# A change to a kernel

A Trainium2 kernel in raw Bass. Each change is traced through the code before it is run; then its result is given, and at the end why.

## The inputs

From the reference program:

~~~python
D_MODEL = 1024
BATCH = 1
SEQ = 256
DEPTH = 2
MEM_LEN = 256
EPS = 1e-6
MIX_WIDTH = D_MODEL
GROUP_WIDTH = MIX_WIDTH // 4
GLA_HEADS = 4
GLA_DV = GROUP_WIDTH // GLA_HEADS
GLA_DK = GLA_DV // 2
GLA_RANK = 16
GLA_TAU = 16.0
GLA_CHUNK = 64
POOL_WINDOWS = (2, 4, 8, 16)
POOL_GROUPS = len(POOL_WINDOWS)
POOL_CG = GROUP_WIDTH // POOL_GROUPS
DSA_HEADS = 4
DSA_DH = GROUP_WIDTH // DSA_HEADS
IDX_HEADS = 8
IDX_DIM = 32
DSA_TOPK_MAX = 256
DSA_QBLOCK = 128
SGU_GROUPS = 4
SGU_CHUNK = 128
SGU_CG = GROUP_WIDTH // SGU_GROUPS
REL_BUCKETS = 32
REL_MAX_DIST = 128
XA_HEADS = 4
XA_DH = 64
D_FF = 2816
N_EXPERTS = 8
TOP_K = 2
D_FF_EXPERT = 3584
IN_SPLITS = (
    GLA_HEADS * GLA_DK, GLA_HEADS * GLA_DK, GROUP_WIDTH, GROUP_WIDTH, GLA_RANK,
    GROUP_WIDTH,
    GROUP_WIDTH, GROUP_WIDTH, GROUP_WIDTH, IDX_HEADS * IDX_DIM, IDX_DIM, IDX_HEADS,
    2 * GROUP_WIDTH,
)
IN_WIDTH = sum(IN_SPLITS)
kernel_name = 'hybrid_parallel_group_block'
F32 = jnp.float32
~~~

The reference program's inputs, by name, type and shape:

~~~text
x: float32 [1, 256, 1024]
mem: float32 [1, 256, 1024]
rel_bias: float32 [32, 4]
final_norm: float32 [1024]
norm_mix: float32 [2, 1024]
w_in: float32 [2, 1024, 2616]
gla_wa2: float32 [2, 16, 128]
gla_ba: float32 [2, 128]
gla_norm: float32 [2, 256]
pool_w: float32 [2, 4, 64, 64]
pool_b: float32 [2, 4, 64]
pool_scale: float32 [2, 256]
sgu_ln_g: float32 [2, 256]
sgu_ln_b: float32 [2, 256]
sgu_w: float32 [2, 4, 128, 128]
sgu_b: float32 [2, 4, 128]
w_out: float32 [2, 1024, 1024]
norm_xa: float32 [2, 1024]
norm_mem: float32 [2, 1024]
xa_wq: float32 [2, 1024, 256]
xa_wkv: float32 [2, 1024, 512]
xa_wo: float32 [2, 256, 1024]
norm_ffn: float32 [2, 1024]
ffn_w1: float32 [1, 1024, 2816]
ffn_w3: float32 [1, 1024, 2816]
ffn_w2: float32 [1, 2816, 1024]
router: float32 [1, 1024, 8]
moe_w1: float32 [1, 8, 1024, 3584]
moe_w3: float32 [1, 8, 1024, 3584]
moe_w2: float32 [1, 8, 3584, 1024]
~~~

## The kernel

This version passes the check below. Parts that the changes do not touch are left out, as marked.

~~~python
import math
from contextlib import ExitStack
import numpy as np
import concourse.bass as bass
from concourse import mybir
P = 128
F32 = mybir.dt.float32
F32R = mybir.dt.float32r
I32 = mybir.dt.int32
U8 = mybir.dt.uint8
ALU = mybir.AluOpType
ACT = mybir.ActivationFunctionType
AX = mybir.AxisListType.X
SEQ, D, DEPTH, MEM = 256, 1024, 2, 256
TT = SEQ // P
KT = D // P
GW = 256
EPS = 1e-6
HEADS = 4
GLA_DK, GLA_DV, GLA_RANK, CHUNK = 32, 64, 16, 64
IDX_HEADS, IDX_DIM, TOPK = 8, 32, 64
# ... lines 22 to 24 left out
N_EXP, FE, FF = 8, 3584, 2816
BUCKETS, MAX_DIST = 32, 128
IN_W = 2616
RING = 7
LAYER_TURNS = 5
JOB_TURNS = 3
FC = 512
# ... lines 32 to 42 left out
UNIT_OF = {x: u for u, x in enumerate(JOB_UNITS)}
CUTS = [(u, *cut) for u in range(len(JOB_UNITS))
        for cut in (((0, 1024), (1024, 2048), (2048, 4096)) if u < 2 else ((0, 2048), (2048, 4096)))]
JOB_PIECES = len(CUTS)
LAST = {u: i for i, (u, _, _) in enumerate(CUTS)}
FFN_TILES = (4, 3, 3, 3, 3, 3, 3)
FFN_PIECES = [x for f in range(FF // P) for x in ((1, f), (3, f), (2, f - 1)) if x[1] >= 0] + [(2, FF // P - 1)]
FFN_EARLY = 2
# ... lines 51 to 74 stand in the diff
        for u, (kind, d, part) in enumerate(JOB_UNITS):
            c0 = FC * d
            if kind == "out":
                out[e, u] = rows_on_partitions(inputs["moe_w2"][0, e, c0:c0 + FC, :]).reshape(P, 4096)
            else:
                r0 = D // 2 * part
                both = [inputs[name][0, e, r0:r0 + D // 2, c0:c0 + FC] for name in ("moe_w1", "moe_w3")]
                out[e, u] = rows_on_partitions(np.concatenate(both, axis=1)).reshape(P, 4096)
# ... lines 83 to 98 left out
def place(u, first=False):
    if first and u < RING:
        return SLOTS[u], 0
    return SLOTS[(u - len(EXTRA)) % RING], (u - len(EXTRA)) // RING
def unit_end(*unit, first=False):
    return place(UNIT_OF[unit], first)
def on(eng, x):
    return x if isinstance(x, int) else eng.snap(x)
AHEAD = 2
# ... lines 108 to 114 stand in the diff
WOUT_ORDER = (1, 0, 3, 2)
# ... lines 116 to 129 stand in the diff
def shape_constants():
    c = np.zeros((P, CONST_W), np.float32)
    r = np.arange(P)
    s = np.arange(256)
    def put(name, v):
        c[:, CONST[name][0]:CONST[name][1]] = v
    put("ident", np.eye(P))
    put("vis", np.where(s[None, :] <= P + r[:, None], 0.0, NEG))
    put("reset", np.where(s % CHUNK == 0, 0.0, 1.0)[None, :])
    put("bd", (r[:, None] // GLA_DK == s[None, :] // GLA_DV))
    put("tril", r[None, :] <= r[:, None])
    inv = np.zeros((P, 2, 256), np.float32)
    for g, w in enumerate(WINDOWS):
        inv[64 * (g % 2):64 * (g % 2) + 64, g // 2, :] = 1.0 / np.minimum(s + 1, w).astype(np.float32)
    put("inv", inv.reshape(P, 512))
    put("before", r[:, None] < r[None, :])
    put("ones", 1.0)
# ... lines 147 to 152 stand in the diff
    n = np.maximum(255 - np.arange(384), 0)
    exact = BUCKETS // 2
    nf = np.maximum(n, 1).astype(np.float32)
    large = exact + (np.log(nf / np.float32(exact)) / np.float32(math.log(MAX_DIST / exact))
                     * np.float32(BUCKETS - exact)).astype(np.int32)
    bucket = np.where(n < exact, n, np.minimum(large, BUCKETS - 1))
    onehot = (np.arange(BUCKETS)[:, None] == bucket[None, :]).astype(np.float32)
    flip = np.ascontiguousarray(np.eye(P, dtype=np.float32)[::-1])
    return c, gla, onehot, flip
def build(nc, A, out):
    ctx = ExitStack()
    with ctx:
        def sb(name, shape, dt=F32):
            return ctx.enter_context(nc.sbuf_tensor(name, shape, dt))
        def sem(name):
            return ctx.enter_context(nc.semaphore(name))
        ring_at = (nc.sbuf_base + 31) // 32 * 32
        ring = sb("ring", [P, RING, 4096])
# ... lines 171 to 178 left out
        xnT = sb("xnT", [P, KT, SEQ])
# ... lines 180 to 182 left out
        qidx = sb("qidx", [P, 1024])
# ... lines 184 to 226 left out
        s_act = nc.alloc_sbuf_tensor_at("s_act", [P, 4, 4, SMALL], F32, offset=bias_at, align_bytes=32)
        r2_at = nc.sbuf_base
        r2 = sb("r2", [P, 2048])
# ... lines 230 to 236 stand in the diff
        wis = sb("wis", [P, TT, IDX_HEADS])
        score_at = nc.sbuf_base
# ... lines 239 to 243 left out
        zeros = sb("zeros", [P, GW])
# ... lines 245 to 252 left out
        def cc(name, a=0, b=None):
            lo, hi = CONST[name]
            return cst[:, lo + a:hi if b is None else lo + b]
        ident = cc("ident")
        ps = [ctx.enter_context(nc.psum_tensor(f"bank{i}", [P, 512], F32)) for i in range(8)]
        def v3(t, a, b, x):
            return t[:, a:b].rearrange("p (x y) -> p x y", x=x)
        def job_no(j):
            return nc.s_assert_within(j, 2, MAX_JOBS - 2, skip_runtime_bounds_check_because="a last job follows it")
        def xT(kt, bank0=0):
            return ps[bank0 + kt // 2][:, 256 * (kt % 2):256 * (kt % 2) + 256]
# ... lines 264 to 271 left out
        rel = v3(r2, 0, 2048, 8)
        qbd = r2[:, 0:1024].rearrange("p (t h i) -> p t h i", t=2, h=4)
# ... lines 274 to 280 stand in the diff
        lgm = [xnT[:, 0:2, :].rearrange("p k (x y) -> p (k x) y", x=2), xnT[:, 4:8, :]]
        prb = lgm
        pT_mix = [v3(glab, 0, 512, 4), v3(qidx, 0, 1024, 8)]
        prx = [v3(r2, 0, 1024, 4), v3(r2, 1024, 2048, 4)]
        pT_x = [v3(qidx, 0, 1024, 8), v3(gla, 0, 1024, 8)]
# ... lines 286 to 290 left out
        f_sum = v3(wsT[:, :, :].rearrange("p a b -> p (a b)"), 0, 512, 2)
        xnf = xnT[:, :, :].rearrange("p k m -> p (k m)")
        j_sil = memT[:, 4:8, :].rearrange("p a b -> p (a b)")
        j_act = nc.alloc_sbuf_tensor_at("j_act", [P, 2 * FC], F32, offset=cst_at + 4 * CONST["vis"][0], align_bytes=32)
# ... lines 295 to 301 stand in the diff
        ss, rms, rs = st[:, 0:2], st[:, 2:4], st[:, 4:6]
        s_mx, s_sum, s_rec = st[:, 8:16], st[:, 16:24], st[:, 24:32]
# ... lines 304 to 307 left out
        names = """loaded_h loaded_mem loaded_cst loaded_const loaded_prow loaded_par bias_row bias_rows
            bias_hank stored v_chain a_chain
            g_chain bias_ps hank_ps bias_done h_upd rms_ready diag_ready rows0_ps xT_ps xT_v xT_a
            par_free zeroed wkv_scaled pcol_ps pcol_done wsm_done ws_ps ws_done la_ready ls_ready b_ready
# ... lines 312 to 318 stand in the diff
        arrived_extra = [sem(f"arrived_extra{x}") for x in range(len(EXTRA))]
        slot_free = [sem(f"slot_free{i}") for i in range(RING)]
# ... lines 321 to 327 stand in the diff
        block = ctx.enter_context(nc.Block())
        def chain(eng, s):
            n = [0]
            def link(ins):
                n[0] += 1
                ins.then_inc(s, 1)
                eng.wait_ge(s, n[0])
# ... lines 335 to 338 left out
        def rows(ap, n):
# ... lines 340 to 366 left out
        def _(sp):
            sp.dma_start(h[:, 0, :], A["x"][0, 0:P, :]).then_inc(S["loaded_h"], 16)
            sp.dma_start(h[:, 1, :], A["x"][0, P:SEQ, :]).then_inc(S["loaded_h"], 16)
            sp.dma_start(ident, consts[:, 0:P]).then_inc(S["loaded_cst"], 16)
            sp.dma_start(cst[:, P:CONST_W], consts[:, P:CONST_W]).then_inc(S["loaded_cst"], 16)
            for layer in range(DEPTH):
                lay = bass.ds(layer, 1)
# ... lines 374 to 383 left out
                sp.dma_start(prow[R_SB:R_SB + 4, :], A["sgu_b"][lay].rearrange("e g t -> (e g) t"))\
                  .then_inc(S["loaded_prow"], 16)
                def packed(name, *at):
                    lo, hi = PACKED[name, *at]
                    return A["packed"][lo:hi].rearrange("(p n) -> p n", p=P)
                def unit(t, s, dst, src):
# ... lines 390 to 401 stand in the diff
                            sp.dma_start(pwbd[r0:r0 + 64, g // 2, r0:r0 + 64],
                                         A["pool_w"][lay, g].rearrange("e c d -> (e c) d")).then_inc(S["loaded_par"], 16)
                        if layer < 1:
                            sp.dma_start(gla[0:BUCKETS, 0:384], onehot).then_inc(S["loaded_const"], 16)
                            sp.dma_start(kdec[0:BUCKETS, 0:HEADS], A["rel_bias"]).then_inc(S["loaded_const"], 16)
                            sp.dma_start(glab[:, 0:P], flip).then_inc(S["loaded_const"], 16)
                            sp.dma_start(memr, A["mem"][0].rearrange("(t p) d -> p t d", p=P))\
# ... lines 409 to 420 left out
            def job_loads(j, e):
                first = isinstance(j, int)
                turns = turns_at(lambda x: on(sp, x), j, 2 * LAYER_TURNS - 2)
                ex = bass.ds(e, 1)
                for u in range(len(JOB_UNITS)):
# ... lines 426 to 433 left out
                    else:
                        slot, t = place(u, first)
                        sp.wait_ge(slot_free[slot], 1)
                        sp.wait_ge(slot_free[slot], turns[t])
                        sp.dma_start(ring[:, slot, :], src).then_inc(arrived[slot], 16)
            sp.wait_ge(S["par_free"], DEPTH + 1)
            sp.dma_start(nffn, A["norm_ffn"][DEPTH - 1:DEPTH, :].broadcast_to([P, D])).then_inc(S["loaded_par"], 16)
            job_loads(0, 0)
            sp.wait_ge(S["jobs_ready"], 1)
# ... lines 443 to 446 left out
            sp.wait_ge(slot_free[FNORM_SLOT], 1)
            sp.wait_ge(slot_free[FNORM_SLOT], sp.snap(n_jobs * JOB_TURNS + (2 * LAYER_TURNS - 2 + FNORM_TURN)))
# ... lines 449 to 457 left out
        def _(gp):
# ... lines 459 to 463 left out
            gp.memset(zeros[:, :], 0.0).then_inc(S["zeroed"], 1)
# ... lines 465 to 474 left out
            for layer in range(DEPTH):
                L1 = (layer + 1)
                first, second = (layer * 2 + 1), (layer * 2 + 2)
                landed1 = (layer * (16 * LAYER_TURNS) + 32)
                restart()
                gp.wait_ge(S["scored"], second)
# ... lines 481 to 497 left out
                gp.wait_ge(g_ev["bu"], L1)
# ... lines 499 to 517 left out
        def _(act):
# ... lines 519 to 523 left out
            def normed_out(layer, no, dst, g0, bank0=0):
                for b in (1, 3):
                    act.wait_ge(S["xT_ps"], count(layer, no, 4, 4 if g0 is None else b + 1))
                    for kt in (2 * b, 2 * b + 1):
                        i = act.activation(dst[:, kt, :], xT(kt, bank0), ACT.Copy,
                                           scale=1.0 if g0 is None else pcol[:, g0 + kt:g0 + kt + 1])
                    i.then_inc(S["xT_a"], 1)
            act.wait_ge(S["zeroed"], 1)
            for layer in range(DEPTH):
                L1 = (layer + 1)
                first, second = (layer * 2 + 1), (layer * 2 + 2)
                ended = [(layer * LAYER_TURNS + (t + 2)) for t in range(2)]
                def group(name):
                    act.wait_ge(g_ps[name], ended[ENDS[name][1]] if name in ENDS else L1)
# ... lines 538 to 546 left out
                def out_of(name, dst, src, func=ACT.Copy):
                    group(name)
                    act.activation(dst, src, func).then_inc(g_ev[name], 1)
                def parameters():
                    act.wait_ge(S["pcol_ps"], L1)
                    act.activation(pcol[:, :], ps[3][:, 0:N_ROWS], ACT.Copy).then_inc(S["pcol_done"], 1)
                    act.wait_ge(S["pcol_done"], L1)
# ... lines 554 to 562 stand in the diff
                if layer < 1:
                    act.wait_ge(S["loaded_mem"], 48)
                    for t in range(TT):
                        root_mean(memr, bias[:, :, :].rearrange("p h x -> p (h x)"), t)
                restart()
                act.wait_ge(S["dots_ps"], first)
# ... lines 569 to 574 left out
                act.activation(wsT[:, :, :], v3(ps[4], 0, 512, 4), ACT.Copy).then_inc(S["ws_done"], 1)
# ... lines 576 to 583 left out
                act.wait_ge(S["scored"], first)
# ... lines 585 to 594 left out
                act.activation(enb, bs, ACT.Exp, scale=-1.0 / 16.0).then_inc(S["eb_ready"], 1)
# ... lines 596 to 601 left out
                def rows_split(n):
                    act.wait_ge(arrived[ROWS[n]], (layer * (16 * LAYER_TURNS) + 32))
                    act.activation(row_hi(n), ring[:, ROWS[n], 0:2048], ACT.Copy).then_inc(S["bias_row"], 1)
# ... lines 605 to 607 left out
                act.activation(kdr, v3(ps[2], 0, 256, 2), ACT.Copy).then_inc(S["kdr_done"], 1)
# ... lines 609 to 616 left out
                def softmax_rows(t):
                    act.wait_ge(S["lg"], first if t else second)
# ... lines 619 to 631 left out
                act.activation(pT_mix[1][:, 4:8, :], v3(ps[2], 0, 512, 4), ACT.Copy).then_inc(S["pt1_a"], 1)
# ... lines 633 to 635 left out
                act.activation(mix_hi[:, 6:8, :], v3(ps[7], 0, 512, 2), ACT.Copy).then_inc(S["mt_a"], 1)
# ... lines 637 to 639 left out
                for t in range(TT):
                    act.wait_ge(S["xmx"], second if t else first)
                    for hh in range(HEADS):
                        k = 4 * t + hh
                        c0 = 256 * (hh // 2)
# ... lines 645 to 647 left out
                for t in range(TT):
                    act.wait_ge(S["xpt_ps"], second if t else first)
                    act.activation(pT_x[t][:, 4:8, :], v3(ps[5 + 2 * t], 0, 512, 4), ACT.Copy)\
                       .then_inc(S["xpt_a"], 1)
                def split(i):
                    w = FFN_PIECES[i][0]
                    u, begins, _, weights = ffn_piece(i)
# ... lines 655 to 657 left out
                    act.activation(as_piece(w, ffn_hi(i)), weights, ACT.Copy).then_inc(S["hi_ready"], 1)
                def early():
                    if layer < 1:
                        act.wait_ge(g_ps["xout"], ENDS["xout"][1] + 2)
# ... lines 662 to 677 left out
            for b in (1, 3):
                act.wait_ge(S["xT_ps"], count(1, norm_no(1, 2), 4, b + 1))
                for kt in (2 * b, 2 * b + 1):
# ... lines 681 to 687 stand in the diff
                else:
                    act.wait_ge(slot_free[OUT_END[0]], on(act, j * JOB_TURNS + 2 * LAYER_TURNS - 2))
                act.activation(y_hi[:, half, :], ps[6 + half][:, :], ACT.Copy).then_inc(S["j_ya"], 1)
            act.wait_ge(S["top_diff"], 1)
            act.activation(s_e, s_d, ACT.Exp).then_inc(S["top_exp"], 1)
            def this_job(j):
                act.wait_ge(S["j_cv"], on(act, j * 2 + 2))
                act.activation(j_gate.unsqueeze(2), jobt[:, :, 1, bass.ds(j, 1)], ACT.Copy)
                act.activation(hot_now, hot, ACT.Copy).then_inc(S["j_now"], 1)
            def hot_turned(j1):
                act.wait_ge(S["j_gtps"], j1)
                act.activation(hotT[:, :, :], v3(ps[0], 0, 256, 2), ACT.Copy).then_inc(S["j_gt"], 1)
            def small_job(j):
# ... lines 701 to 703 left out
                def rows_out(d):
                    s, t = unit_end("rows", d, 1, first=isinstance(j, int) and j == 0)
                    act.wait_ge(slot_free[s], ended[t])
                    act.activation(j_act[:, FC * (d % 2):FC * (d % 2) + FC], ps[d % 2][:, :], ACT.Copy).then_inc(S["j_a"], 1)
                def silu(d):
                    act.wait_ge(S["j_tps"], cn[d])
                    act.activation(v3(s_sil[d % 2], 0, 256, 4), v3(ps[4 + d % 2], 0, 512, 4)[:, :, 0:SMALL], ACT.Silu)\
                       .then_inc(S["j_th"], 1)
                act.wait_ge(S["j_gps"], j1)
                for b in range(2):
                    i = act.activation(xs[:, 4 * b:4 * b + 4, :], v3(ps[2 + b], 0, 512, 4)[:, :, 0:SMALL], ACT.Copy)
                i.then_inc(S["j_gh"], 1)
# ... lines 716 to 725 left out
            act.wait_ge(S["jobs_ready"], 1)
# ... lines 727 to 729 left out
            def full_job(j, f):
# ... lines 731 to 736 left out
                def rows_out(d):
                    s, t = unit_end("rows", d, 1)
                    act.wait_ge(slot_free[s], ended[t])
                    act.activation(j_sil[:, FC * (d % 2):FC * (d % 2) + FC], ps[2 * (d % 2)][:, :], ACT.Silu)\
                       .then_inc(S["j_s"], 1)
                def turned_hi(d):
                    act.wait_ge(S["j_tps"], cn[d])
                    if d == NCH - 1:
                        act.wait_ge(S["j_gtps"], j1)
                    fs = slice(4 * (d % 2), 4 * (d % 2) + 4)
                    act.activation(at_hi[:, fs, :], v3(ps[4 + d % 2], 0, 512, 4), ACT.Copy).then_inc(S["j_th"], 1)
                def split(i):
                    u, lo, hi = CUTS[i]
# ... lines 750 to 753 left out
                    if user == JOB_PIECES - 1:
                        act.wait_ge(slot_free[OUT_END[0]], began)
                    elif user in ENDS_OF:
                        s, t = unit_end(*ENDS_OF[user])
                        act.wait_ge(slot_free[s], ended[t])
# ... lines 759 to 797 left out
        def _(dve):
# ... lines 799 to 809 left out
            def normed_out(layer, no, dst, g0, bank0=0):
                for b in (0, 2):
                    dve.wait_ge(S["xT_ps"], count(layer, no, 4, 4 if g0 is None else b + 1))
# ... lines 813 to 825 left out
            for layer in range(DEPTH):
                L1 = (layer + 1)
                first, second = (layer * 2 + 1), (layer * 2 + 2)
                ended = [(layer * LAYER_TURNS + (t + 2)) for t in range(2)]
                def group(name):
                    dve.wait_ge(g_ps[name], ended[ENDS[name][1]] if name in ENDS else L1)
# ... lines 832 to 845 left out
                def out_of(name, dst, src):
                    group(name)
                    dve.tensor_copy(dst, src).then_inc(g_ev[name], 1)
                factors(layer, norm_no(layer, 0))
                dve.wait_ge(S["pcol_done"], L1)
                normed_out(layer, norm_no(layer, 0), xnT, R_MIX)
                dve.wait_ge(S["loaded_par"], par)
                for g in range(4):
# ... lines 854 to 864 stand in the diff
                    dve.wait_ge(S["rel"], first if t else second)
                    for hh in range(IDX_HEADS):
                        i = dve.scalar_tensor_tensor(sc, rel[:, hh, 0:n], wis[:, t, hh:hh + 1], vis if hh == 0 else sc,
                                                     mult, add)
                        if hh < IDX_HEADS - 1:
                            link(i)
                    link(i)
                    dve.memset(st[:, 95:96], 0.0).then_inc(S["scored"], 1)
                    for _ in range(TOPK // 8):
                        link(dve.max(m8[:, :], sc))
                        link(dve.match_replace(sc, m8[:, :], sc, MARK))
                    link(dve.tensor_scalar(sc, sc, HALF, -1.0e30, ALU.is_gt, mult))
# ... lines 877 to 883 stand in the diff
                link(dve.scalar_tensor_tensor(la, la, 0.0, eb, amin, sub))
                dve.tensor_tensor_scan(bs, cc("reset"), la, 0.0, mult, add).then_inc(S["b_ready"], 1)
                dve.wait_ge(S["eb_ready"], L1)
                dve.scalar_tensor_tensor(aqT, aqT, float(GLA_DK ** -0.5), eb, mult, mult).then_inc(S["qe_ready"], 1)
# ... lines 888 to 895 left out
                dve.wait_ge(g_ev["ag"], L1)
# ... lines 897 to 901 left out
                def moments(t):
                    dve.wait_ge(g_ev[f"uv{t}"], L1)
# ... lines 904 to 908 left out
                def logits(t, n):
                    dve.wait_ge(S["lg_ps"], first if t else second)
# ... lines 911 to 953 left out
                for t in range(TT):
                    for g in range(4):
                        dst = uvg[:, t, 64 * g:64 * g + 64]
                        c0 = 256 * t + 64 * g
# ... lines 958 to 1020 left out
                def split(i):
                    w = FFN_PIECES[i][0]
                    _, _, _, weights = ffn_piece(i)
# ... lines 1024 to 1067 left out
                dve.tensor_tensor(y_lo[half][:, :], ps[6 + half][:, :], y_hi[:, half, :], sub).then_inc(S["j_yv"], 1)
# ... lines 1069 to 1101 left out
                link(dve.tensor_tensor(eq, eq, per_tile(cc("erev")), mult))
# ... lines 1103 to 1108 left out
            dve.tensor_tensor(sel, k1, k2, add).then_inc(S["sel_ready"], 1)
# ... lines 1110 to 1136 left out
            link(dve.tensor_tensor_scan(upto, cc("ones", 0, 16), full, 0.0, mult, add))
            link(dve.tensor_scalar(rest, full[:, 0:8], -1.0, 1.0, mult, add))
            link(dve.memset(rest[:, 0:1], 0.0))
            link(dve.tensor_tensor_scan(seen, cc("ones", 0, 8), rest, 0.0, mult, add))
# ... lines 1141 to 1152 left out
            link(dve.tensor_tensor(where, cc("iota", 1, njob + 1).unsqueeze(2).broadcast_to([P, njob, 16]), per_expert(num, 16),
                                   ALU.is_equal))
            link(dve.tensor_tensor(both, where[:, :, 0:8], where[:, :, 8:16], add))
            link(dve.memset(both[:, 0, 0:1], 1.0))
            link(dve.tensor_tensor(each, both, per_expert(cc("eidx"), 8), mult))
            link(dve.tensor_reduce(tab[:, 2:2 + njob], each, AX, add))
            dve.tensor_copy(tabi[0:1, 0:14], tab[0:1, 0:14]).then_inc(S["jobs_ready"], 1)
            link(dve.scalar_tensor_tensor(full, cc("limit"), float(SMALL), cc("limit"), ALU.is_ge, mult))
# ... lines 1161 to 1163 left out
            link(dve.tensor_scalar(early, cc("iota", 0, njob), fulls, -float(SMALL), ALU.is_ge, mult))
            link(dve.tensor_scalar(m_late, cc("iota", 1, njob + 1), tab[:, 0:1], float(SMALL), ALU.is_ge, mult))
# ... lines 1166 to 1199 left out
            def full_job(j, f):
# ... lines 1201 to 1208 left out
                    dve.tensor_tensor(j_act[:, cs], j_sil[:, cs], ps[2 * (d % 2) + 1][:, :], mult).then_inc(S["j_a"], 1)
# ... lines 1210 to 1212 left out
                    dve.tensor_tensor(at_lo[:, fs, :], v3(ps[4 + d % 2], 0, 512, 4), at_hi[:, fs, :], sub).then_inc(S["j_t"], 1)
                def split(i):
                    u, lo, hi = CUTS[i]
                    dve.wait_ge(S["hi_ready"], pieces + (i + 1))
                    slot, _ = place(u)
# ... lines 1218 to 1264 left out
        def _(pe):
# ... lines 1266 to 1269 left out
            def normed(layer, no, b):
                pe.wait_ge(S["xT_a" if b % 2 else "xT_v"], count(layer, no, 2, b // 2 + 1))
# ... lines 1272 to 1286 left out
            def on_features(dst, w, src=xnT, no=None):
                for k in range(KT):
                    if no is not None and k % 2 == 0:
                        normed(layer, no, k // 2)
                    i = mm(dst, w[:, k, :], src[:, k, :], start=k == 0, stop=k == KT - 1)
                return i
            def on_tokens(dst, w, t, src=xnT):
                for k in range(KT):
                    i = mm(dst, src[:, k, P * t:P * t + P], w[:, k, :], start=k == 0, stop=k == KT - 1)
                return i
            for s in range(RING):
                pe.sem_inc(slot_free[s], 1)
# ... lines 1299 to 1302 left out
            def split_products(i, steps, ends, rows0=False):
                n = 0
                for dst, xh, xl, wh, wl, opens, closes in steps:
                    for x, y in ((xh, wh), (xl, wh), (xh, wl)):
# ... lines 1307 to 1309 left out
                        elif n == 1 and ends is not None:
                            ins.then_inc(slot_free[ends], 1)
# ... lines 1312 to 1315 left out
            for layer in range(DEPTH):
                L1 = (layer + 1)
                first, second = (layer * 2 + 1), (layer * 2 + 2)
# ... lines 1319 to 1326 stand in the diff
                transposes(layer, norm_no(layer, 0), h, busy=(4 if layer else 0, 0))
                pe.wait_ge(arrived[U_QI], landed[0])
                w = w_in(U_QI)
                for m in range(2):
# ... lines 1331 to 1340 stand in the diff
                        .then_inc(S["bias_ps"], 1)
                pe.wait_ge(S["loaded_par"], par)
                def dots(t, n):
                    for hh in range(IDX_HEADS):
                        r0 = 32 * (hh % 4)
                        c0 = 256 * (hh // 4)
                        i = mm(ps[hh % 4][:, c0:c0 + n], qiT[r0:r0 + 32, hh // 4, P * t:P * t + P],
                               kiT[r0:r0 + 32, 0:n], start=True, stop=True, tile_position=(r0, 0))
# ... lines 1349 to 1351 left out
                else:
                    pe.wait_ge(arrived[U_A], landed[0])
                    on_features(ps[6][:, 0:256], w_in(U_A)[:, :, 0:P])
# ... lines 1355 to 1360 stand in the diff
                    keep_busy(6, 3)
                pe.wait_ge(S["wsm_done"], L1)
                for g in range(4):
                    i = pe.transpose(ps[4][:, P * g:P * g + P], wsr[:, g, :], ident)
                i.then_inc(S["ws_ps"], 1)
                pe.wait_ge(arrived[U_A], landed[0])
                w = w_in(U_A)
                for m in range(layer, 2):
                    i = on_features(ps[6][:, 256 * m:256 * m + 256], w[:, :, P * m:P * m + P])
                i.then_inc(g_ps["a"], 1)
                for t in range(TT):
                    i = on_tokens(ps[7][:, 256 * t:256 * t + 256], w[:, :, 256:512], t)
                i.then_inc(g_ps["av"], 1)
# ... lines 1374 to 1377 left out
                        i = mm(ps[4 + i2][:, :], glab[:, 0:P], hank[i2][:, :, :], start=True, stop=True)
                    i.then_inc(S["hank_ps"], 1)
                pe.wait_ge(S["rel"], first)
                dots(0, P).then_inc(S["dots_ps"], 1)
                pe.wait_ge(arrived[U_AG], landed[0])
# ... lines 1383 to 1389 stand in the diff
                pe.wait_ge(arrived[U_CQ], landed[0])
                pe.wait_ge(g_ev["av"], L1)
                w = w_in(U_CQ)
                on_features(ps[7][:, 0:256], w[:, :, 0:P])
                pe.wait_ge(g_ev["a"], L1)
                pe.wait_ge(g_ev["lr"], L1)
                mm(ps[6][:, 0:256], wa2[:, :], lrT, start=True, stop=True).then_inc(g_ps["logit"], 1)
                on_features(ps[7][:, 256:512], w[:, :, P:2 * P]).then_inc(g_ps["q"], 1)
                for m in range(2):
                    i = on_features(ps[4][:, 256 * m:256 * m + 256], w[:, :, 256 + P * m:384 + P * m])
                i.then_inc(g_ps["k"], 1)
                pe.wait_ge(arrived[U_CV], landed[0])
                pe.wait_ge(g_ev["ag"], L1)
                for t in range(TT):
                    i = on_tokens(ps[5][:, 256 * t:256 * t + 256], w_in(U_CV), t)
                i.then_inc(g_ps["cv"], 1)
# ... lines 1406 to 1419 left out
                i.then_inc(g_ps["bu"], 1)
                pe.wait_ge(arrived[U_UV], landed[0])
                pe.wait_ge(g_ev["q"], L1)
                on_tokens(ps[7][:, :], w_in(U_UV), 0).then_inc(g_ps["uv0"], 1)
                pe.wait_ge(g_ev["k"], L1)
                on_tokens(ps[4][:, :], w_in(U_UV), 1).then_inc(g_ps["uv1"], 1)
# ... lines 1426 to 1430 left out
                def attend(t, n, keys, banks, name):
                    for hh in range(HEADS):
                        r0 = 64 * (hh % 2)
                        c0 = n * (hh // 2)
# ... lines 1435 to 1443 left out
                def transpose_rows(bank, src):
                    for k in range(2):
                        for t in range(TT):
                            c0 = 256 * k + P * t
                            i = pe.transpose(ps[bank][:, c0:c0 + P], src[:, t, P * k:P * k + P], ident)
                    return i
                pe.wait_ge(g_ev["cv"], L1)
                pe.wait_ge(g_ev["bu"], L1)
# ... lines 1452 to 1454 left out
                pe.wait_ge(g_ev["uv0"], L1)
# ... lines 1456 to 1458 left out
                i.then_inc(g_ps["kx"], 1)
# ... lines 1460 to 1486 left out
                for t in range(TT):
                    for g in range(4):
                        c0 = 256 * t + 64 * g
# ... lines 1490 to 1558 left out
                for t in range(TT):
                    pe.wait_ge(S["xp"], second if t else first)
                    if t:
                        pe.wait_ge(g_ev["vx"], L1)
# ... lines 1563 to 1566 left out
                for t in range(TT):
                    pe.wait_ge(S["xpt_v"], second if t else first)
                    pe.wait_ge(S["xpt_a"], second if t else first)
# ... lines 1570 to 1582 left out
                i.then_inc(g_ps["xout"], 1)
                if layer < 1:
# ... lines 1585 to 1603 left out
                    for i, (w, f) in enumerate(FFN_PIECES):
                        if i < FFN_EARLY:
                            continue
                        u, _, ends, _ = ffn_piece(i)
# ... lines 1608 to 1619 left out
                        else:
                            dst = f_bank(w, f)
                            for k in range(KT):
# ... lines 1623 to 1626 left out
                                ins = mm(dst[:, 0:SEQ], wl[:, k, :], x_both[:, k, 0:SEQ], start=False, stop=k == KT - 1,
                                         skip_group_check=True)
                                if k == 0 and ends:
                                    ins.then_inc(slot_free[slot_of(u)], 1)
                            ins.then_inc(S["f_h"], 1)
                    ins.then_inc(S["f_y"], 1)
# ... lines 1633 to 1651 stand in the diff
                    i = mm(ps[6 + half][:, 256 * q:256 * q + 256], zeros[:, 0:P], zeros[:, :], start=True, stop=True)
            i.then_inc(S["j_yps"], 1)
            keep_busy(4, 2)
            pe.wait_ge(S["sel_ready"], 1)
            sel = score[:, :, :].rearrange("p a b -> p (a b)")[:, 80:96]
            before_, ones = cc("before"), cc("ones")
# ... lines 1658 to 1661 left out
            mm(ps[5][:, 16:24], ones, sel[:, 8:16], start=False, stop=True).then_inc(S["rank_ps"], 1)
            def gather(n, b):
                pe.wait_ge(S["j_g"], n)
# ... lines 1665 to 1668 left out
                if b:
                    i.then_inc(S["j_gps"], 1)
# ... lines 1671 to 1673 left out
            def combine(j):
                pe.wait_ge(S["j_gt"], on(pe, j + 1))
                pe.wait_ge(S["j_yv"], on(pe, j * 2 + 2))
# ... lines 1677 to 1681 left out
            def turn(d, cn):
                pe.wait_ge(S["j_a"], cn[d])
                for f in range(4):
                    c0 = FC * (d % 2) + P * f
                    i = pe.transpose(ps[4 + d % 2][:, P * f:P * f + P], j_act[:, c0:c0 + P], ident)
                i.then_inc(S["j_tps"], 1)
            def turned_hot():
                for t in range(TT):
                    i = pe.transpose(ps[0][:, P * t:P * t + P], hot_now[:, t, :], ident)
                i.then_inc(S["j_gtps"], 1)
            def small_job(j, last=False):
                cn = [on(pe, j * NCH + (c + 1)) for c in range(NCH)]
                j1, j2 = on(pe, j + 1), on(pe, j + 2)
                first = isinstance(j, int) and j == 0
# ... lines 1696 to 1700 left out
                def here(u):
                    if first and u in EXTRA:
                        pe.wait_ge(arrived_extra[EXTRA.index(u)], 16)
# ... lines 1704 to 1706 left out
                def used(i, u):
                    if not (first and u in EXTRA):
                        i.then_inc(slot_free[place(u, first)[0]], 1)
# ... lines 1710 to 1728 left out
                def out_of(d):
                    pe.wait_ge(S["j_t"], cn[d])
                    here(UNIT_OF["out", d, 0])
                    out_half(d, 0)
                    if d == NCH - 2:
                        turn(NCH - 1, cn)
                    out_half(d, 2)
# ... lines 1736 to 1761 left out
            def full_job(j, f):
                cn = [pe.snap(j * NCH + (c + 1)) for c in range(NCH)]
                j2, pieces = pe.snap(j + 2), pe.snap(f * JOB_PIECES + (len(FFN_PIECES) - JOB_PIECES))
                def piece(i):
                    u, begin, end = CUTS[i]
                    kind, d, part = JOB_UNITS[u]
                    slot, _ = place(u)
                    lo = ring_lo[slot]
# ... lines 1770 to 1796 left out
                def out_of(d):
                    pe.wait_ge(S["j_t"], cn[d])
                    last = LAST[UNIT_OF["out", d, 0]]
                    piece(last - 1)
                    if d == NCH - 2:
                        turn(NCH - 1, cn)
                    piece(last)
# ... lines 1804 to 1847 left out
~~~

## The check

Each version is built for the chip and then run in the instruction-level simulator with its race detector on. The run must end, and the outputs must be finite and agree with the reference within bounds. A version can fail by a data race, a semaphore race, a deadlock, NaN or inf, wrong values, a read of memory that it has not written, or a refusal by the build. The simulator fills memory that was never written with NaN and refuses most reads of bytes that still belong to an earlier tile.

## Change 1, to the kernel above

~~~diff
--- before.py
+++ after.py
@@ -51,24 +51,26 @@
 FFN_WHERE = [(c, k, n) for c, n in enumerate(FFN_TILES) for k in range(n)]
 def packed_blocks():
     for layer in range(DEPTH):
-        for s, (lo, hi) in enumerate(IN_UNITS):
-            yield ("in_units", layer, s), "w_in", layer, (0, D), (lo, hi)
-        yield ("wkv", layer), "xa_wkv", layer, (0, D), (0, 2 * GW)
+        for s, columns in enumerate(IN_UNITS):
+            yield ("in_units", layer, s), "w_in", layer, (0, D), columns
+        yield ("wkv", layer), "xa_wkv", layer, (0, D), ((0, 2 * GW),)
         for i, m in enumerate(WOUT_ORDER):
-            yield ("wout", layer, i), "w_out", layer, (256 * m, 256 * m + 256), (0, D)
-        yield ("wq", layer), "xa_wq", layer, (0, D), (0, GW)
-        yield ("wo", layer), "xa_wo", layer, (0, GW), (0, D)
+            yield ("wout", layer, i), "w_out", layer, (256 * m, 256 * m + 256), ((0, D),)
+        yield ("wq", layer), "xa_wq", layer, (0, D), ((0, GW),)
+        yield ("wo", layer), "xa_wo", layer, (0, GW), ((0, D),)
     for c, n in enumerate(FFN_TILES):
         f0 = P * sum(FFN_TILES[:c])
         for w, name in enumerate(("ffn_w1", "ffn_w3")):
-            yield ("ffn", 3 * c + w), name, 0, (0, D), (f0, f0 + n * P)
-        yield ("ffn", 3 * c + 2), "ffn_w2", 0, (f0, f0 + n * P), (0, D)
+            yield ("ffn", 3 * c + w), name, 0, (0, D), ((f0, f0 + n * P),)
+        yield ("ffn", 3 * c + 2), "ffn_w2", 0, (f0, f0 + n * P), ((0, D),)
 def rows_on_partitions(block):
     rows, cols = block.shape
     return np.ascontiguousarray(block.reshape(rows // P, P, cols).swapaxes(0, 1)).reshape(-1)
+def columns_of(rows, columns):
+    return np.concatenate([np.zeros((len(rows), hi), np.float32) if lo is None else rows[:, lo:hi] for lo, hi in columns], axis=1)
 def pack_weights(inputs):
-    return np.concatenate([rows_on_partitions(inputs[name][index, r0:r1, c0:c1])
-                           for _, name, index, (r0, r1), (c0, c1) in packed_blocks()])
+    return np.concatenate([rows_on_partitions(columns_of(inputs[name][index, r0:r1], columns))
+                           for _, name, index, (r0, r1), columns in packed_blocks()])
 def pack_experts(inputs):
     out = np.empty((N_EXP, len(JOB_UNITS), P, 4096), np.float32)
     for e in range(N_EXP):
@@ -108,7 +110,12 @@
 NEG, MARK, HALF = -3.0e38, -3.4e38, -3.2e38
 C_AQ, C_AV, C_AG, C_LR, C_BU = 0, 256, 512, 768, 784
 C_CQ, C_CK, C_CV, C_QI, C_KI, C_WI, C_UV = 1040, 1296, 1552, 1808, 2064, 2096, 2104
-IN_UNITS = ((C_QI, C_UV), (0, 512), (C_AG, C_BU), (C_CQ, C_CV), (C_CV, C_QI), (C_BU, C_CQ), (C_UV, IN_W))
+QUADRANT = 32
+AT_LR, AT_WI = QUADRANT, 2 * QUADRANT
+IN_UNITS = (((C_QI, C_WI), (C_LR, C_BU), (None, AT_WI - AT_LR - GLA_RANK), (C_WI, C_UV)),
+            ((0, 512),), ((C_AG, C_LR),), ((C_CQ, C_CV),), ((C_CV, C_QI),), ((C_BU, C_CQ),), ((C_UV, IN_W),))
+def unit_width(s):
+    return sum(hi if lo is None else hi - lo for lo, hi in IN_UNITS[s])
 U_QI, U_A, U_AG, U_CQ, U_CV, U_BU, U_UV = range(7)
 U_WKV, U_WOUT, U_WQ, U_WO = 0, 1, 5, 6
 SLOTS = (1, 2, 3, 4, 5, 0, 6)
@@ -116,14 +123,15 @@
 FNORM_SLOT, FNORM_TURN = place(0)
 OUT_END = unit_end("out", NCH - 1, 0)
 PACKED, _at = {}, 0
-for _key, _, _, (_r0, _r1), (_c0, _c1) in packed_blocks():
-    PACKED[_key] = (_at, _at + (_r1 - _r0) * (_c1 - _c0))
+for _key, _, _, (_r0, _r1), _columns in packed_blocks():
+    PACKED[_key] = (_at, _at + (_r1 - _r0) * sum(hi if lo is None else hi - lo for lo, hi in _columns))
     _at = PACKED[_key][1]
 R_MIX, R_XA, R_MEM, R_FFN, R_BA, R_PB, R_PS, R_SB, N_ROWS = 0, 8, 16, 24, 32, 33, 35, 37, 41
+LG_ROWS = 3 * QUADRANT + N_EXP
 CONST = {}
 _at = 0
 for _name, _w in (("ident", P), ("vis", 256), ("reset", 256), ("bd", 256), ("tril", P), ("inv", 512),
-                  ("before", P), ("ones", P), ("iota", P), ("eidx", 8), ("erev", 8), ("limit", 16)):
+                  ("before", P), ("ones", P), ("iota", P), ("eidx", 8), ("erev", 8), ("limit", 16), ("parts", 8)):
     CONST[_name] = (_at, _at + _w)
     _at += _w
 CONST_W = _at
@@ -147,6 +155,7 @@
     put("iota", r[None, :])
     put("eidx", np.arange(8)[None, :])
     put("erev", 8 - np.arange(8)[None, :])
+    put("parts", (r[:, None] % QUADRANT == np.arange(8)[None, :]))
     put("limit", np.concatenate(([SMALL], np.full(N_EXP - 1, SMALL - 1), [SMALL + P], np.full(N_EXP - 1, P)))[None, :])
     gla = ((r[:, None] <= r[None, :]) & (r[:, None] // CHUNK == r[None, :] // CHUNK)).astype(np.int32)
     gla = np.ascontiguousarray(np.tile(gla[:, None, :], (1, HEADS, 1)).reshape(P, HEADS * P)).astype(np.float32)
@@ -230,7 +239,7 @@
         bc = sb("bc", [P, 3, GW])
         wsT = sb("wsT", [P, 4, P])
         pwbd = sb("pwbd", [P, 2, P])
-        wa2 = sb("wa2", [GLA_RANK, P])
+        wa2 = sb("wa2", [AT_LR + GLA_RANK, P])[AT_LR:AT_LR + GLA_RANK, :]
         prow = sb("prow", [N_ROWS, P])
         pcol = sb("pcol", [P, N_ROWS])
         routw = sb("routw", [P, KT, N_EXP])
@@ -274,7 +283,8 @@
         attT = r2[:, 1024:2048].rearrange("p (t n) -> p t n", t=2)
         qiT = v3(qidx, 0, 512, 2)
         kiT = qidx[:, 512:768]
-        lrT = qidx[0:GLA_RANK, 768:1024]
+        lrT = qidx[AT_LR:AT_LR + GLA_RANK, 768:1024]
+        wiT = qidx[AT_WI:AT_WI + IDX_HEADS, 768:1024]
         aqT, akT, eb, enb = (gla[:, 256 * i:256 * i + 256] for i in range(4))
         la, bs = glab[:, 0:256], glab[:, 256:512]
         kdT, kdr = kdec[:, 0:256], v3(kdec, 256, 512, 2)
@@ -295,7 +305,7 @@
         assert CONST["inv"][1] - CONST["vis"][0] >= 2 * FC
         s_sil = [wsT[:, 2 * x:2 * x + 2, :].rearrange("p a b -> p (a b)") for x in range(2)]
         nffn = uvg[:, :, :].rearrange("p a b -> p (a b)")
-        lgT = wsT[0:N_EXP, 0:2, :].rearrange("p a b -> p (a b)")
+        lgT = wsT[0:LG_ROWS, 0:2, :].rearrange("p a b -> p (a b)")
         hot, hot_now = (bc[:, i, :].rearrange("p (t s) -> p t s", t=2) for i in range(2))
         fnorm = ring[:, FNORM_SLOT, 0:D]
         hank = [kxT, vx]
@@ -312,7 +322,7 @@
             eb_ready qe_ready r2_zero qbd_done kd_ready att_ps att_done kd_ps kdr_done kv_ps s_ready o_ps osq
             ms_gla r_gla og_done pool_out vms vr vn_done sg_ps od_done pt1_ps pt0_ps pt1_v pt1_a pt0_v pv_ps
             oc_done mt_ps mt_v mt_a xpv_ps ox_done xo_ps xo_done f_y f_x f_xh f_h f_s f_a  rlog_ps top_diff top_exp
-            sel_ready rank_ps jobs_ready j_now j_s j_a j_tps j_th j_t j_yps j_yv j_ya j_g j_gps j_gtps j_gh j_gl
+            sel_ready rank_ps wi_ps jobs_ready j_now j_s j_a j_tps j_th j_t j_yps j_yv j_ya j_g j_gps j_gtps j_gh j_gl
             j_gt j_c1 j_cv hi_ready lo_ready piece_free fin scored dots_ps rel lg p xmx xp xpt_ps xpt_a lg_ps xlg_ps xpt_v mto_ps""".split()
         S = {n: sem(n) for n in names}
         arrived = [sem(f"arrived{i}") for i in range(RING)]
@@ -321,7 +331,7 @@
         GROUPS = ("qi", "ki", "a", "av", "lr", "ag", "logit", "q", "k", "cv", "bu", "uv0", "uv1", "kx", "vx", "y", "xq", "wout", "xout")
         ENDS = {"ki": (U_QI, 0), "av": (U_A, 0), "ag": (U_AG, 0), "k": (U_CQ, 0), "cv": (U_CV, 0), "bu": (U_BU, 0),
                 "uv1": (U_UV, 0), "vx": (U_WKV, 1), "xq": (U_WQ, 1), "wout": (U_WOUT + 3, 1), "xout": (U_WO, 1)}
-        g_ps = {n: slot_free[ENDS[n][0]] if n in ENDS else sem(f"ps_{n}") for n in GROUPS}
+        g_ps = {n: slot_free[ENDS[n][0]] if n in ENDS else sem(f"ps_{n}") for n in GROUPS if n != "lr"}
         g_ev = {n: sem(f"ev_{n}") for n in GROUPS if n not in ("logit", "wout", "xout")}
         consts, glam, onehot, flip = A["consts"], A["glam"], A["onehot"], A["flip"]
         rev = nc.dram_tensor("bias_scratch", (HEADS, 384), F32, kind="Internal")
@@ -390,12 +400,12 @@
                     sp.wait_ge(slot_free[s], 1)
                     sp.wait_ge(slot_free[s], turn[t])
                     sp.dma_start(dst, src).then_inc(arrived[s], 16)
-                for s, (lo, hi) in enumerate(IN_UNITS):
-                    unit(0, s, ring[:, s, 0:KT * (hi - lo)], packed("in_units", layer, s))
+                for s in range(len(IN_UNITS)):
+                    unit(0, s, ring[:, s, 0:KT * unit_width(s)], packed("in_units", layer, s))
                     if s == 0:
                         for i, name in enumerate(("gla_norm", "sgu_ln_g", "sgu_ln_b")):
                             sp.dma_start(bc[:, i, :], A[name][lay].broadcast_to([P, GW])).then_inc(S["loaded_par"], 16)
-                        sp.dma_start(wa2[:, :], A["gla_wa2"][lay].rearrange("e r c -> (e r) c")).then_inc(S["loaded_par"], 16)
+                        sp.dma_start(wa2, A["gla_wa2"][lay].rearrange("e r c -> (e r) c")).then_inc(S["loaded_par"], 16)
                         sp.dma_start(wsr, A["sgu_w"][lay].rearrange("e g t s -> t (e g) s")).then_inc(S["loaded_par"], 16)
                         for g in range(4):
                             r0 = 64 * (g % 2)
@@ -554,9 +564,8 @@
                 norm(0, R_MIX, parameters)
                 group("ki")
                 for q in range(4):
-                    act.activation(kiT[32 * q:32 * q + 32, :], ps[5][0:32, 0:256], ACT.Copy)
-                act.activation(wis[:, :, :], v3(ps[5], 256, 272, 2), ACT.Copy,
-                               scale=float(IDX_HEADS ** -0.5 * IDX_DIM ** -0.5)).then_inc(g_ev["ki"], 1)
+                    i = act.activation(kiT[32 * q:32 * q + 32, :], ps[5][0:32, 0:256], ACT.Copy)
+                i.then_inc(g_ev["ki"], 1)
                 if layer < 1:
                     act.wait_ge(S["bias_ps"], 1)
                     act.activation(gla[0:HEADS, 512:896], ps[7][0:HEADS, 0:384], ACT.Copy).then_inc(S["bias_row"], 1)
@@ -681,7 +690,7 @@
                     i = act.activation(xnT[:, kt, :], xT(kt), ACT.Copy, scale=pcol[:, R_FFN + kt:R_FFN + kt + 1])
                 i.then_inc(S["xT_a"], 1)
             act.wait_ge(S["rlog_ps"], 1)
-            act.activation(lgT, ps[4][0:N_EXP, 0:SEQ], ACT.Copy).then_inc(S["xT_a"], 1)
+            act.activation(lgT, ps[4][0:LG_ROWS, 0:SEQ], ACT.Copy).then_inc(S["xT_a"], 1)
             def yrow_out(j, half):
                 if isinstance(j, int) and j == 0:
                     act.wait_ge(S["j_yps"], 1)
@@ -854,11 +863,16 @@
                     i = dve.tensor_tensor(wsr[:, g, :], wsr[:, g, :], cc("tril"), mult)
                 i.then_inc(S["wsm_done"], 1)
                 out_of("qi", qiT, v3(ps[4], 0, 512, 2))
+                group("ki")
+                dve.tensor_copy(wiT, ps[5][AT_WI:AT_WI + IDX_HEADS, 0:256])
+                dve.tensor_copy(lrT, ps[5][AT_LR:AT_LR + GLA_RANK, 0:256]).then_inc(g_ev["lr"], 1)
+                dve.wait_ge(S["wi_ps"], L1)
+                link(dve.tensor_scalar(wis[:, :, :], v3(ps[5], 256, 272, 2), float(IDX_HEADS ** -0.5 * IDX_DIM ** -0.5), None,
+                                       mult))
                 if layer < 1:
                     factors(layer, 2)
                     normed_out(layer, 2, memT, None, 4)
                 restart()
-                dve.wait_ge(g_ev["ki"], L1)
                 def score_and_take(t, n):
                     sc = score[:, t, 0:n]
                     vis = cc("vis", 256 - n)
@@ -877,7 +891,6 @@
                     link(dve.tensor_tensor(sc, sc, vis, add))
                 score_and_take(1, 256)
                 score_and_take(0, P)
-                out_of("lr", lrT, ps[4][0:GLA_RANK, 0:256])
                 group("logit")
                 dve.tensor_scalar(la, ps[6][:, 0:256], pcol[:, R_BA:R_BA + 1], None, add).then_inc(S["la_ready"], 1)
                 dve.wait_ge(S["ls_ready"], L1)
@@ -1319,8 +1332,7 @@
                 prow_in, par = (layer * 128 + 128), (layer * 144 + 144)
                 landed = [(layer * (16 * LAYER_TURNS) + 16 * (t + 1)) for t in range(LAYER_TURNS)]
                 def w_in(u):
-                    lo, hi = IN_UNITS[u]
-                    return v3(ring[:, u, :], 0, KT * (hi - lo), KT)
+                    return v3(ring[:, u, :], 0, KT * unit_width(u), KT)
                 pe.wait_ge(S["loaded_prow"], prow_in)
                 mm(ps[3][:, 64:65], ident, ident[:, 0:1], start=True, stop=True)
                 pe.transpose(ps[3][:, 0:N_ROWS], prow[:, :], ident[0:N_ROWS, 0:N_ROWS]).then_inc(S["pcol_ps"], 1)
@@ -1331,10 +1343,7 @@
                     i = on_features(ps[4][:, 256 * m:256 * m + 256], w[:, :, P * m:P * m + P],
                                     no=None if m else norm_no(layer, 0))
                 i.then_inc(g_ps["qi"], 1)
-                on_features(ps[5][0:32, 0:256], w[:, :, 256:288])
-                for t in range(TT):
-                    i = on_tokens(ps[5][:, 256 + 8 * t:264 + 8 * t], w[:, :, 288:296], t)
-                i.then_inc(g_ps["ki"], 1)
+                on_features(ps[5][0:AT_WI + IDX_HEADS, 0:256], w[:, :, 256:256 + AT_WI + IDX_HEADS]).then_inc(g_ps["ki"], 1)
                 if layer < 1:
                     pe.wait_ge(S["loaded_const"], 48)
                     mm(ps[7][0:HEADS, 0:384], kdec[0:BUCKETS, 0:HEADS], gla[0:BUCKETS, 0:384], start=True, stop=True)\
@@ -1355,6 +1364,11 @@
                 pe.wait_ge(g_ev["qi"], L1)
                 pe.wait_ge(g_ev["ki"], L1)
                 dots(1, 256).then_inc(S["dots_ps"], 1)
+                pe.wait_ge(g_ev["lr"], L1)
+                for t in range(TT):
+                    i = pe.transpose(ps[5][:, 256 + IDX_HEADS * t:256 + IDX_HEADS * (t + 1)], wiT[:, P * t:P * t + P],
+                                     ident[AT_WI:AT_WI + IDX_HEADS, AT_WI:AT_WI + IDX_HEADS])
+                i.then_inc(S["wi_ps"], 1)
                 if layer < 1:
                     pe.wait_ge(S["bias_row"], 1)
                     transposes(layer, 2, memr, 4, then_all=True)
@@ -1383,7 +1397,6 @@
                 pe.wait_ge(S["ws_done"], L1)
                 pe.wait_ge(S["bias_done"], 1)
                 w = w_in(U_AG)
-                on_features(ps[4][0:GLA_RANK, 0:256], w[:, :, 256:272]).then_inc(g_ps["lr"], 1)
                 for t in range(TT):
                     i = on_tokens(ps[5][:, 256 * t:256 * t + 256], w[:, :, 0:256], t)
                 i.then_inc(g_ps["ag"], 1)
@@ -1633,19 +1646,22 @@
             for t in range(TT):
                 pe.wait_ge(S["h_upd"], 11 + t)
                 for kt in range(KT):
-                    i = mm(xT(kt)[:, P * t:P * t + P], h[:, t, P * kt:P * kt + P], ident, start=True, stop=True)
+                    i = pe.transpose(xT(kt)[:, P * t:P * t + P], h[:, t, P * kt:P * kt + P], ident)
                     if t and kt % 2:
                         i.then_inc(S["xT_ps"], 1)
-            for kt in range(KT):
-                if kt % 2 == 0:
-                    b = kt // 2
+            for q in (0, 2):
+                for b in (q, q + 1):
                     normed(1, norm_no(1, 2), b)
-                i = mm(ps[4][0:N_EXP, 0:SEQ], routw[:, kt, :], xnT[:, kt, :], start=kt == 0, stop=kt == KT - 1)
+                for x in range(2):
+                    for b in (q, q + 1):
+                        i = mm(ps[4][QUADRANT * b:QUADRANT * b + N_EXP, 0:SEQ], routw[:, 2 * b + x, :], xnT[:, 2 * b + x, :],
+                               start=x == 0, stop=x == 1, tile_position=(0, QUADRANT * b))
             i.then_inc(S["rlog_ps"], 1)
             keep_busy(6, 1)
             pe.wait_ge(S["xT_a"], count(1, norm_no(1, 2), 2, 3))
             for t in range(TT):
-                i = pe.transpose(ps[5][:, N_EXP * t:N_EXP * t + N_EXP], lgT[:, P * t:P * t + P], ident[0:N_EXP, 0:N_EXP])
+                i = mm(ps[5][:, N_EXP * t:N_EXP * t + N_EXP], lgT[:, P * t:P * t + P], cc("parts")[0:LG_ROWS, :],
+                       start=True, stop=True)
             i.then_inc(S["rlog_ps"], 1)
             for half in range(2):
                 for q in range(2):
~~~

### Trace

1. The hunks in order.
   - Packing now takes lists of column ranges.
   - Unit U_QI gains lr and a zero gap ahead of wi; U_AG loses lr.
   - The constant `parts` and `LG_ROWS = 104` are new.
   - `wa2` moves to partitions 32:48.
   - `lrT` moves to partitions 32:48 of `qidx` columns 768:1024, and `wiT` to 64:72.
   - `lgT` has 104 partitions.
   - Semaphore `wi_ps` is added, and `ps_lr` is removed.
   - The loads use `unit_width`.
   - ACT drops its `wis` copy and increments ki after `kiT`.
   - The router copy has 104 partitions.
   - DVE now makes `wiT`, `lrT` and `wis` early; its wait on ki and its late lr copy go.
   - PE makes one 72-row product in bank 5, transposes wi into bank 5, and drops the lr product in bank 4.
   - The last transposes and the router change.

2. Widths. U_QI holds 288 + 16 + 16 + 8 = 328 columns, so 8 × 328 = 2624 of 4096 elements per slot. From column 256: ki is on output rows 0:32, lr on 32:48, zeros on 48:64, wi on 64:72. The gap is `AT_WI - AT_LR - GLA_RANK` = 64-32-16 = 16. PACKED sums the same widths. U_AG is 256 wide and is read as `w[:, :, 0:256]`. The layout closes.

3. Operands. `wa2` and `lrT` both start at partition 32 with 16 rows, which suits `mm(ps[6][:, 0:256], wa2[:, :], lrT...)`. `wiT` and the identity block both start at 64 with 8 rows, and the diagonal block is an identity. Each transpose gives [128, 8] at columns 256 and 264, and `v3(ps[5], 256, 272, 2)` matches `wis`. DVE copies PSUM partitions 32 and 64 onto the same partitions. All starts are quadrant starts.

4. Can ACT and DVE collide in bank 5? ACT reads `ps[5][0:32, 0:256]`, which is quadrant 0. DVE reads 64:72 and 32:48, quadrants 2 and 1. The Trainium skill, "PSUM — Partial Sum Buffer", states that different quadrants of one bank may be accessed together. PE's transposes write all quadrants, but they follow `pe.wait_ge(g_ev["ki"], L1)` and `pe.wait_ge(g_ev["lr"], L1)`, and `wiT` precedes `lrT` on DVE's FIFO. These accesses are ordered.

5. Can it deadlock? DVE increments lr, then waits wi_ps at 1 (layer 0) or 2 (layer 1). PE reaches wi_ps after qi, ki and lr, all issued earlier on DVE or ACT. No cycle appears. Slot 0's ended value is 2 in layer 0 and 7 in layer 1, and DVE only reads it.

6. Who protects bank 5, columns 256:272, until DVE has read them for `wis`? In the old code ACT read them before incrementing ki, and PE waited ki. Now the reader is `link(dve.tensor_scalar(wis[:, :, :], v3(ps[5], 256, 272, 2)...` after wi_ps, and its link only tells DVE's own chain.
   Layer 0: PE next runs `transposes(layer, 2, memr, 4, then_all=True)` over banks 4 to 7. DVE issues `factors(layer, 2)` after `wis`. If the transposes take those factors, this is ordered; the helper's waits are left out. No finding rests on this branch.

7. Layer 1 has no memory transposes. PE's order after wi_ps (value 2) is:
   - `wsm_done` at 2, which DVE increments before it even copies `qiT`.
   - Transposes into bank 4.
   - arrived U_A, a DMA semaphore; products into banks 6 and 7.
   - `pe.wait_ge(S["rel"], first)` at 3. ACT's printed wait before it is `dots_ps` at 3, already met before wi_ps.
   - `dots(0, P)` into banks 0 to 3.
   - arrived U_AG, another DMA.
   - `ws_done` at 2, ACT's copy of bank 4.
   - `bias_done` at 1, met since layer 0.
   - `on_tokens(ps[5][:, 256 * t:256 * t + 256], w[:, :, 0:256], t)`.
   For t = 0 this already writes bank 5 in all quadrants, and for t = 1 it covers columns 256:512, the very bytes DVE reads.

8. Does any of those waits imply that DVE's `wis` read is done? The next printed DVE increment after it is `scored`. ACT waits `scored` at first only after the wsT copy that gives `ws_done`. GpSimd's waits on `scored` do not feed PE before ag. The removed product `on_features(ps[4][0:GLA_RANK...` carried no wait either. PE waits `g_ev["av"]` and `g_ev["lr"]` only after ag, and lr is incremented before the `wis` read anyway. ACT lines 569 to 574 are left out, but the products they take up come from PE. On the printed lines nothing orders the read with the later write. In time the read normally comes early, yet only timing keeps them apart.

9. Early `lrT`: its bytes are `qidx` columns 768:1024. `qiT` uses 0:512 and `kiT` 512:768. The wide views `pT_mix[1]` and `pT_x[0]` are used later in the layer, and the next layer's write follows PE's ki product. Moving it earlier closes on the printed views.

10. Router. For q = 0, b = 0 and 1 with kt 0, 2, 1, 3; for q = 2, b = 2 and 3 with kt 4, 6, 5, 7. Each b opens at x = 0 and closes at x = 1 in its own quadrant. The same PSUM page confines the bit clearing to the quadrants written, so interleaving is safe. Every tile has row 0, so no two row tiles meet in bank 4. `normed` is called for both b first.

11. `lgT` takes 104 rows, including stale rows 8:32, 40:64 and 72:96. Bank 4 columns 0:256 were written on all partitions by earlier products such as `on_tokens(ps[4][:, :], ...)`, so they are written bytes. `parts` is zero where `r % 32` is at least 8, and elsewhere picks the expert, so four partial sums add to each logit. `wsT` held `f_sum`, but its use precedes h_upd 11 and 12. PE waits xT_a before reading `lgT`. The values agree.

12. The last `h` transposes keep operands, banks 0 to 3 and increments. The constants grow 32 bytes per partition and `wa2` takes the same bytes per partition.

13. Layout, values, quadrants and waits close. What remains is step 7: in layer 1, DVE's read of `ps[5][:, 256:272]` against PE's ag products in the same bank, with no connecting semaphore on the printed lines. A race detector should meet it. The doubt is the left-out ACT lines, which might carry an order. The forecast is a data race in PSUM bank 5.

Verdict before the run: it fails with a data race (chance of passing: 36 in 100).

### Result

The version failed with a data race.

~~~text
PsumBankConflict: PSUM bank conflict (core 0): PE WRITE(bank5) and the earlier DVE READ(bank5) both use PSUM bank 5, partitions 0-31, and nothing orders them: the earlier instruction is DVE instruction #391 and engine PE is only synchronized with DVE instructions through #390.
Prior Instruction I-2514 : DVE TensorScalarPtr wait:S[wi_ps]>=2 out=[dt.float32@wis_set:[[16, 128], [1, 16]]] in=[dt.float32@bank5_set+256:[[512, 128], [1, 16]], 0.06250000000000001] op0=AluOpType.mult reverse0=False op1=AluOpType.bypass reverse1=False apply_transpose=False is_tensor_scalar_addr=False is_scalar_tensor_tensor=False is_tensor_tensor_scan=False negate_second_output=False  update:S[v_chain]++1
Current Instruction I-5306 :  PE Matmult wait:S[bias_done]>=1 out=[dt.float32@bank5_set:[[512, 128], [1, 256]]] in=[dt.float32@ring_set+8192:[[28672, 128], [1, 256]], dt.float32@xnT_set:[[2048, 128], [1, 128]]] start_tensor_calc=True stop_tensor_calc=False tile_size=(128, 128) tile_position=(0, 0) 
~~~

## Trying a fix

Step 7 found it: DVE #391 (I-2514, `wi_ps` >= 2) reads bank 5, and PE's first ag product, I-5306, overwrites it while ordered only through #390. The `wis` read can signal PE; the existing lr semaphore can count it second, with every lr wait renumbered.

~~~diff
--- before.py
+++ after.py
@@ -868,6 +868,7 @@
                 dve.tensor_copy(lrT, ps[5][AT_LR:AT_LR + GLA_RANK, 0:256]).then_inc(g_ev["lr"], 1)
                 dve.wait_ge(S["wi_ps"], L1)
-                link(dve.tensor_scalar(wis[:, :, :], v3(ps[5], 256, 272, 2), float(IDX_HEADS ** -0.5 * IDX_DIM ** -0.5), None,
-                                       mult))
+                dve.tensor_scalar(wis[:, :, :], v3(ps[5], 256, 272, 2), float(IDX_HEADS ** -0.5 * IDX_DIM ** -0.5), None,
+                                  mult).then_inc(g_ev["lr"], 1)
+                dve.wait_ge(g_ev["lr"], second)
                 if layer < 1:
                     factors(layer, 2)
@@ -1365,5 +1366,5 @@
                 pe.wait_ge(g_ev["ki"], L1)
                 dots(1, 256).then_inc(S["dots_ps"], 1)
-                pe.wait_ge(g_ev["lr"], L1)
+                pe.wait_ge(g_ev["lr"], first)
                 for t in range(TT):
                     i = pe.transpose(ps[5][:, 256 + IDX_HEADS * t:256 + IDX_HEADS * (t + 1)], wiT[:, P * t:P * t + P],
@@ -1397,4 +1398,5 @@
                 pe.wait_ge(S["ws_done"], L1)
                 pe.wait_ge(S["bias_done"], 1)
+                pe.wait_ge(g_ev["lr"], second)
                 w = w_in(U_AG)
                 for t in range(TT):
@@ -1406,5 +1408,5 @@
                 on_features(ps[7][:, 0:256], w[:, :, 0:P])
                 pe.wait_ge(g_ev["a"], L1)
-                pe.wait_ge(g_ev["lr"], L1)
+                pe.wait_ge(g_ev["lr"], second)
                 mm(ps[6][:, 0:256], wa2[:, :], lrT, start=True, stop=True).then_inc(g_ps["logit"], 1)
                 on_features(ps[7][:, 256:512], w[:, :, P:2 * P]).then_inc(g_ps["q"], 1)
~~~

Each layer now raises lr twice: after `lrT` (1, then 3) and after the `wis` read (2, then 4). PE transposes at `first` and starts ag at `second`. The second increment needs `wi_ps`, which follows PE's first wait, so no semaphore race or cycle appears. DVE still waits for its own `wis`. The remaining risk is a later fault hidden by this one, in the router or where the old late lr increment ordered left-out lines. Chance of passing: 82 in 100.

The patched version passed the check.

The run confirms that ordering ag after the `wis` read clears the conflict and that counting lr twice per layer builds and ends; the patched version was not run on a chip. It cures the fault. The text of the try says that I-5306 overwrites what DVE reads. I-5306 writes columns 0:256 of bank 5, while DVE reads columns 256:272, and only the ag product for t = 1 writes those columns. PE gives up starting ag before that read. The logit wait at `second` adds no order, since the ag wait comes first in PE's program. No run tested a hunk alone.

## Why change 1 failed

Deciding rule: a write to a PSUM bank has to be ordered after another engine's earlier read of the same bank and quadrant, even where the columns differ. The order comes from a semaphore raised by the read itself, or by a later compute instruction or an explicit drain of its engine, on which the writer waits directly or through a chain of other waits. Before the change, ACT read these columns ahead of its `g_ev["ki"]` increment, for which PE waited.

The Trainium skill, "PSUM — Partial Sum Buffer", says that a TensorE write and a VectorE read overlapping in one bank and quadrant raise `PSUM_COLLISION` and can corrupt the read. A chip is exposed whenever the read comes late.

The trace in hindsight. The forecast was right, and by the right cause. Step 7 decided it: layer 1, PE's waits listed one by one, and the t = 0 product into bank 5.

Step 8 has one false clause: PE waits `g_ev["lr"]` "only after ag". The change adds `pe.wait_ge(g_ev["lr"], L1)` before the wi transposes, as step 4 said. That does not alter the finding, since lr is incremented before the `wis` read.

Step 6's layer 0 branch rested on left-out lines, as did step 8's words on GpSimd and step 11's on when `f_sum` is last used. The result settles step 13's doubt about the left-out ACT lines: they carry no order that covers the read. The patched version supports the closures of steps 10 and 11 in the simulator only.

To carry over. When a PSUM read moves to another engine or later in its queue, find the semaphore incremented by that read, or by a later compute instruction or an explicit drain of its engine, which the bank's next writer waits on, directly or through other engines, and check every layer separately. Count an unordered write by another engine to other columns of the same bank and quadrant as a conflict; accesses in different quadrants do not conflict.
